# Adaptive-norm transformer layer with paged forgetting and sparse attention

A Trainium2 kernel in Tile, and a series of changes to it. Each change is traced through the code, then its result is given.

`first_stage` compresses cached key and value pages over 64 turns, while the norms, the adaptive-modulation chunks and the forget-gate sums are slipped between turns through the `todo` lists. In each turn `rows_turn` transposes a quarter of a reordered page pair on TensorE and splits it into high and low F32R parts, and `cmp_hidden` multiplies these by split weights into PSUM banks. `link` chains every matmul and transpose of this stage, up to the end of its loop, in the order of the code, whereas other engines' ready work may be reordered. Buffers come from tagged slots: `"ro"` has four, `"big"` three, `"x"` two and the PSUM tag `"acc"` two, and a tile holds its slot from its first write until its last access. Later stages project, attend, mix branches and run the MLP.

## The kernel

This version passes the check below. Parts that the changes do not touch are left out, as marked.

~~~python
from contextlib import ExitStack, nullcontext
import concourse.bass as bass
import concourse.tile as tile
from concourse import mybir
F32 = mybir.dt.float32
F32R = mybir.dt.float32r
BF16 = mybir.dt.bfloat16
I32 = mybir.dt.int32
AF = mybir.ActivationFunctionType
OP = mybir.AluOpType
AX = mybir.AxisListType
P = 128
D = 1024
NK = D // P
SEQ = 512
NB = 8
NS = 64
NT = SEQ + NS
HALF = NT // 2
TOK = 2080
DFF = 4096
NPHYS = 160
EPS = 1e-6
NEG = -1.0e30
LOW = -3.0e38
C_FQ, C_FK, C_FV, C_FF, C_NQ, C_CK, C_SK, C_SV, C_WK, C_WV, C_NG = (
    0, 512, 640, 768, 776, 1288, 1544, 1672, 1800, 1928, 2056)
TILES = [(0, 128), (128, 128), (256, 128), (384, 128), (512, 64)]
def dram(ap, offset, pattern):
    return bass.AP(tensor=ap.tensor, offset=ap.offset + offset, ap=pattern)
def three(a, b):
    return ((a[0], b[0]), (a[1], b[0]), (a[0], b[1]))
class Step:
    def __init__(self, tc, I, O):
        self.tc, self.nc, self.I, self.O = tc, tc.nc, I, O
        self.turn = 0
        self.chain = None
        self.paged = []
        self.top = ExitStack()
        self.const = self.pool("const", self.top)
        self.keep = self.pool("keep", self.top)
        self.ps = self.top.enter_context(tc.tile_pool(name="ps", bufs=1, space=bass.MemoryType.PSUM))
        self.small = self.pool("small", self.top, bufs=2)
    def pool(self, name, ctx, bufs=1, **kw):
        return ctx.enter_context(self.tc.tile_pool(name=name, bufs=bufs, reuse_waits="tile", **kw))
    def bank(self, tag, bufs, name):
        return self.ps.tile([P, 512], F32, tag=tag, bufs=bufs, name=name)
    def trb(self, name):
        return self.bank("tr", 2, name)
    def mmb(self, name):
        return self.bank("mm", 4, name)
    def accb(self, name):
        return self.bank("acc", 2, name)
    def mm(self, out, a, b, start, stop):
        self.link(self.nc.tensor.matmul(out, a, b, start=start, stop=stop, skip_group_check=True))
    def tr(self, out, in_):
        n = in_.shape[0]
        self.link(self.nc.tensor.transpose(out, in_, self.identF[:n, :n]))
    def link(self, ins):
        if self.chain:
            self.tc.add_manual_dep(ins.ins, self.chain, mybir.DependencyInfo(
                mybir.DependencyClass.NoSync, mybir.DependencyReason.DATA), reason="order")
        if self.chain is not None:
            self.chain = ins.ins.name
    def tt(self, out, a, b, op):
        self.nc.vector.tensor_tensor(out, a, b, op=op)
# ... lines 67 to 71 left out
    def stt(self, out, a, s, b, op0, op1):
        self.nc.vector.scalar_tensor_tensor(out, a, s, b, op0=op0, op1=op1)
    def act(self, out, in_, f=AF.Copy, **kw):
        self.nc.scalar.activation(out, in_, f, **kw)
    def cp(self, out, in_):
        self.nc.vector.tensor_copy(out, in_)
# ... lines 78 to 86 left out
    def split(self, h, l, x, eng=None):
        self.act(h, x)
        (eng or self.nc.vector).tensor_tensor(l, x, h.bitcast(F32), op=OP.subtract)
    def rsqrt(self, out, ss, inv):
        sh = list(out.shape)
        tag = "_".join(map(str, sh[1:]))
        x, h, t = [self.small.tile(sh, F32, tag=f"nt{a}{tag}", name=f"nt{a}{self.turn}") for a in "xht"]
        i = self.small.tile(sh, I32, tag=f"nti{tag}", name=f"nti{self.turn}")
        self.turn += 2
        self.ts(x, ss, inv, EPS, OP.mult, OP.add)
        self.ts(h, x, -0.5, None, OP.mult)
        self.ts(i, x.bitcast(I32), 1, None, OP.logical_shift_right)
        self.ts(i, i, -1.0, float(0x5F3759DF), OP.mult, OP.add)
        y = i.bitcast(F32)
        for n in range(3):
            self.tt(t, y, y, OP.mult)
            self.tt(t, t, h, OP.mult)
            self.stt(out, t, 1.5, y, OP.add, OP.mult)
            y = out
# ... lines 106 to 108 left out
    def by_page(self, b, pieces):
        nc = self.nc
        for p in range(16):
            with self.tc.issue_after(self.paged[-16]) if len(self.paged) >= 16 else nullcontext():
                n = nc.sync.value_load(self.ptp[0:1, 16 * b + p:16 * b + p + 1], min_val=0, max_val=NPHYS - 1)
                page = self.I["cache_nsa_kv"][0, bass.ds(n, 1)].rearrange("o (q c) e g d -> (o q) c (e g d)", q=8)
                for t, cs, es in pieces:
                    ins = nc.sync.dma_start(t[8 * p:8 * p + 8], page[:, cs, es])
                self.paged.append(ins.ins)
    def stream(self, pool, src, shape, tag, uid, raws=2, bufs=2, parts=2):
        nc = self.nc
        wh = pool.tile(shape, F32R, tag=tag + "h", bufs=bufs, name=f"{tag}h{uid}")
        wl = pool.tile(shape, F32R, tag=tag + "l", bufs=bufs, name=f"{tag}l{uid}")
        n = shape[1] // parts
        for i in range(parts):
            s = slice(n * i, n * i + n)
            raw = pool.tile([P, n] + shape[2:], F32, tag=tag + "r", bufs=raws, name=f"{tag}r{uid}_{i}")
# ... lines 126 to 130 left out
    def cols(w, c0, n):
        v = w[0, :, c0:c0 + n].rearrange("(k p) c -> p k c", p=P)
        return lambda s: [((slice(None),), v[:, s])]
    def const_tile(self, name, shape, dt=F32):
        t = self.const.tile(shape, dt, name=name)
        setattr(self, name, t)
        return t
    def field(self, name, ops):
        t = self.const.tile([P, 1], I32, name=name + "_i")
# ... lines 140 to 145 left out
    def page_rows(self, pe):
        nc, I, ts, cp, c = self.nc, self.I, self.ts, self.cp, self.const_tile
        ptr = pe.tile([16, NB], I32, name="ptr")
        nc.sync.dma_start(ptr, dram(I["page_table"], 0, [[1, 16], [16, NB]]))
        nc.sync.dma_start(c("ptp", [1, P], I32), I["page_table"].rearrange("b n -> (b n)")[None, :])
        pgi = pe.tile([16, P], I32, name="pgi")
        nc.gpsimd.iota(pgi, pattern=[[1, 16], [0, 8]], base=0, channel_multiplier=-1)
        nc.gpsimd.iota(c("pidx", [P, 1], I32), pattern=[[0, 1]], base=0, channel_multiplier=1)
        nc.gpsimd.iota(c("jp", [P, P], I32), pattern=[[1, P]], base=0, channel_multiplier=-1)
        pgs = pe.tile([16, P], F32, name="pgs")
        ts(pgs, pgi, 0.0, None, OP.is_equal)
        self.field("t_row", [(OP.bitwise_and, 7)])
        ptf = pe.tile([16, NB], F32, name="ptf")
        cp(ptf, ptr)
        b0 = self.trb("b0")
        self.mm(b0[:, 0:NB], pgs, ptf, True, True)
        cp(c("pt", [P, NB], I32), b0[:, 0:NB])
        self.ck_idx = c("ck_idx", [P, NB], I32)
        ts(self.ck_idx, self.pt, 8.0, self.t_row, OP.mult, OP.add)
        self.tok_idx = c("tok_idx", [P, 2, 16, NB], I32)
        for j in range(16):
            ts(self.tok_idx[:, 0, j, :], self.ck_idx, 32.0, float(2 * j), OP.mult, OP.add)
        ts(c("identF", [P, P]), self.jp, 0.0, None, OP.is_equal)
        self.nsa_rows = I["cache_nsa_kv"].rearrange("o n t (h e) g d -> (o n t h) (e g d)", h=2)
        self.fox_rows = I["cache_fox_kv"].rearrange("o n (q t) e g d -> (o n q) (t e g d)", q=32)
        self.lf_rows = I["cache_fox_logf"].rearrange("o n (q t) h -> (o n q) (t h)", q=8)
    def constants(self):
        nc, I, ts, cp, c = self.nc, self.I, self.ts, self.cp, self.const_tile
        gains = c("gains", [8, P])
        pos = c("pos", [32, P])
        chan = c("chan", [64, P])
        for i, n in enumerate("kv"):
            nc.scalar.dma_start(pos[16 * i:16 * i + 16], I[f"cmp_pos_{n}"].rearrange("o (j c) d -> (o j) (c d)", c=2))
        nc.scalar.dma_start(chan[0:48], I["b_ada"].rearrange("o (j p) -> (o j) p", p=P))
        nc.scalar.dma_start(chan[48:56], I["norm1_g"].rearrange("o (j p) -> (o j) p", p=P))
        nc.scalar.dma_start(chan[56:64], I["norm2_g"].rearrange("o (j p) -> (o j) p", p=P))
        for i, n in enumerate(["fox_qn_g", "nsa_qn_g", "nsa_kn_cmp_g"]):
            nc.scalar.dma_start(gains[i:i + 1].rearrange("o (a d) -> o a d", a=2),
                                dram(I[n], 0, [[64, 1], [0, 2], [1, 64]]))
        b1 = self.trb("b1")
        self.tr(b1[:, 72:104], pos)
        self.tr(b1[:, 8:72], chan)
        self.tr(b1[:, 0:3], gains[0:3])
        cp(c("posT", [P, 32]), b1[:, 72:104])
        cp(c("chT", [P, 64]), b1[:, 8:72])
        gcol = c("gcol", [P, 3])
        ts(gcol[:, 0:2], b1[:, 0:2], 0.125, None, OP.mult)
        cp(gcol[:, 2:3], b1[:, 2:3])
    def late_constants(self):
        nc, I, ts, c, jp, field = self.nc, self.I, self.ts, self.const_tile, self.jp, self.field
        for j in range(16):
            ts(self.tok_idx[:, 1, j, :], self.ck_idx, 32.0, float(2 * j + 1), OP.mult, OP.add)
        self.q_idx = c("q_idx", [P, 4, NB], I32)
        for h in range(4):
            ts(self.q_idx[:, h, :], self.ck_idx, 4.0, float(h), OP.mult, OP.add)
        nc.vector.memset(c("ones", [P, P]), 1.0)
        field("prow", [])
        field("p_hi", [(OP.arith_shift_right, 3)])
        field("p63", [(OP.bitwise_and, 63)])
        field("p31", [(OP.bitwise_and, 31)])
        field("g_row", [(OP.bitwise_and, 63), (OP.arith_shift_right, 5)])
        h_row = field("h_row", [(OP.bitwise_and, 63), (OP.arith_shift_right, 3)])
        sl = c("slope_i", [P, 1], I32)
        ts(sl, h_row, -1.0, 126.0, OP.mult, OP.add)
        ts(sl, sl, 23, None, OP.logical_shift_left)
        self.slope = sl.bitcast(F32)
        kgain = c("kgain", [P, 3, 64])
        for i, n in enumerate(["fox_kn_g", "nsa_kn_slc_g", "nsa_kn_win_g"]):
            nc.scalar.dma_start(kgain[:, i, :], dram(I[n], 0, [[0, P], [1, 64]]))
        nc.scalar.dma_start(c("bfox", [P, 8]), dram(I["b_fox_f"], 0, [[0, P], [1, 8]]))
        ts(c("identB", [P, P], BF16), jp, 0.0, None, OP.is_equal)
        ts(c("diagB", [P, P], BF16), jp, 0.0, NEG, OP.is_gt, OP.mult)
        ts(c("triU", [P, P]), jp, 0.0, None, OP.is_ge)
    def ada_start(self, pl):
        nc = self.nc
        c9 = pl.tile([9, D], F32, tag="ro", bufs=4, name="c9")
        nc.sync.dma_start(c9[0:1], self.I["c_prompt"])
        nc.sync.dma_start(c9[1:9], self.I["c_sample"])
        c9t = pl.tile([9, D], F32, tag="ro", bufs=4, name="c9t")
        self.act(c9t, c9, AF.Tanh, scale=0.5)
        self.stt(c9t, c9t, 1.0, c9, OP.add, OP.mult)
        self.cT = self.adw[:, 4736:4992].rearrange("p (k r) -> p k r", k=NK)
        nc.vector.memset(self.cT, 0.0)
        bc = self.trb("bc")
        for k in range(NK):
            self.tr(bc[:, 16 * k:16 * k + 9], c9t[:, P * k:P * k + P])
        self.ts(self.cT[:, :, 0:9], bc[:, 0:128].rearrange("p (k r) -> p k r", r=16)[:, :, 0:9], 0.5, None, OP.mult)
    def ada_load(self, ch, w):
        self.nc.sync.dma_start(w, self.I["w_ada"][0, :, 256 * ch:256 * ch + 256].rearrange("(k p) e -> p k e", p=P))
    def ada(self, ch, w, part, s):
        nc, cT, modT = self.nc, self.cT, self.modT
        pb = self.mmb(f"ada{ch}")
# ... lines 238 to 247 left out
    def ada_first_load(self, pe, ch):
        w = self.adas[ch] = pe.tile([P, NK, 256], F32, tag="big", bufs=3, name=f"wada{ch}")
        self.ada_load(ch, w)
    def ada_first(self, pe, ch):
        self.ada(ch, self.adas[ch], pe.tile([P, 256], F32, tag="adap", bufs=2, name=f"adap{ch}"),
                 pe.tile([P, 2, 9], F32, tag="adas", bufs=2, name=f"adas{ch}"))
    def ada_later(self, n=1):
        a = self.adw
        for ch in range(self.adn, min(self.adn + n, 24)):
            e = ch % 2
            w = a[:, 2048 * e:2048 * e + 2048].rearrange("p (k c) -> p k c", k=NK)
            self.ada_load(ch, w)
            self.ada(ch, w, a[:, 4096 + 256 * e:4352 + 256 * e],
                     a[:, 4608 + 18 * e:4626 + 18 * e].rearrange("p (j r) -> p j r", j=2))
        self.adn = min(self.adn + n, 24)
    def cmp_raw(self, pe, kv):
        n = "kv"[kv]
        raw = pe.tile([P, 16, P], F32, tag="big", bufs=3, name=f"w1raw{n}")
        self.nc.sync.dma_start(raw, self.I[f"cmp_w1_{n}"][0].rearrange("(j p) h -> p j h", p=P))
        self.w1raw.append(raw)
    def cmp_weights(self, pl):
        r1 = self.keep.tile([P, 5 * D], F32R, tag="r1", bufs=1, name="w1hlk")
        w1 = [r1[:, 0:4 * D].rearrange("p (e j h) -> p e j h", e=2, j=16),
              pl.tile([P, 2, 16, P], F32R, name="w1hlv")]
        self.cmpw = [(w[:, 0], w[:, 1]) for w in w1]
        for i in (0, 2, 1, 3):
            for kv in range(2):
                s = slice(4 * i, 4 * i + 4)
                self.split(w1[kv][:, 0, s], w1[kv][:, 1, s], self.w1raw[kv][:, s])
        self.ring = []
        for i in range(3):
            xh = pl.tile([P, 514], F32R, name=f"xh{i}") if i else r1[:, 4 * D:4 * D + 514]
            xl = pl.tile([P, 514], F32R, name=f"xl{i}")
            self.nc.vector.memset(xh[:, 512:514].bitcast(F32), 0.0)
            self.nc.vector.memset(xl[:, 512:514].bitcast(F32), 0.0)
            self.ring.append((xh, xl))
    def cmp_second(self):
        self.w2 = []
        for n in "kv":
            w2 = self.keep.tile([P, 64], F32, name=f"w2{n}")
            w2r = self.keep.tile([P, 64], F32, name=f"w2raw{n}")
            self.nc.scalar.dma_start(w2r, self.I[f"cmp_w2_{n}"][0])
            self.ts(w2, w2r, 0.5, None, OP.mult)
            self.w2.append(w2)
    def cmp_bias(self, pe):
        self.cmpb = self.keep.tile([P, 2], F32, name="cmpb")
        pb = self.mmb("posb")
        for kv in range(2):
            for j in range(4):
                for i in range(4):
                    n = 16 * kv + 4 * j + i
                    self.mm(pb[32 * i:32 * i + 32, P * kv:P * kv + P], self.posT[:, n:n + 1].to_broadcast([P, 32]),
                            self.w1raw[kv][:, 4 * j + i, :], j == 0, j == 3)
        part = pe.tile([P, 256], F32, tag="adap", bufs=2, name="posp")
        self.act(part, pb[:, 0:256])
        tb = self.trb("posbt")
        for kv in range(2):
            self.tr(tb[:, P * kv:P * kv + P], part[:, P * kv:P * kv + P])
        self.nc.vector.tensor_reduce(self.cmpb, tb[:, 0:256].rearrange("p (k i r) -> p k r i", k=2, i=4)[:, :, 0, :],
                                     axis=AX.X, op=OP.add)
    def silu2(self, pool, hb, W, bias, tag, uid):
        xb = pool.tile([P, W], F32, tag=tag + "x", name=f"{tag}x{uid}")
        self.act(xb, hb, AF.Identity, bias=bias)
        th = pool.tile([P, W], F32, tag=tag + "t", bufs=2, name=f"{tag}t{uid}")
# ... lines 312 to 314 left out
    def rms_cols(self, pool, ob, n, G, tag, uid):
        ov = ob[:n, 0:64 * G].rearrange("p (g d) -> p g d", d=64)
        sq = pool.tile([P, G, 64], F32, tag=tag + "q", name=f"{tag}q{uid}")
        self.act(sq[:n], ov, AF.Square)
        ss = self.small.tile([P, G], F32, tag=tag + "s", name=f"{tag}s{uid}")
        self.nc.vector.tensor_reduce(ss[:n], sq[:n], axis=AX.X, op=OP.add)
        rs = self.small.tile([P, G], F32, tag=tag + "r", name=f"{tag}r{uid}")
        self.rsqrt(rs[:n], ss[:n], 1.0 / 64)
        kn = pool.tile([P, G, 64], F32, tag=tag + "n", name=f"{tag}n{uid}")
        self.tt(kn[:n], ov, rs[:n, :, None].to_broadcast([n, G, 64]), OP.mult)
        return kn
    BY_PAGE = (2, 3, 6)
    def cmp_pages(self, pe, b):
        self.cpg[b] = pe.tile([P, 16, 256], F32, tag="cpg", bufs=2, name=f"cpg{b}")
        self.by_page(b, [(self.cpg[b], slice(0, 16), slice(0, 256))])
    def cmp_load(self, pe, n):
        i, q = n // 4, n % 4
        rs = []
        for b in (2 * i, 2 * i + 1):
            if b in self.BY_PAGE:
                rs.append(self.cpg[b][:, 4 * q:4 * q + 4])
                continue
            r = pe.tile([P, 4, 256], F32, tag="craw", bufs=4, name=f"craw{b}_{q}")
            for c in range(4):
                self.gather(r[:, c, :], self.nsa_rows, self.tok_idx[:, 0, 4 * q + c, b:b + 1])
            rs.append(r)
        self.raws[n] = rs
    def cmp_order(self, pl, n):
        self.ros[n] = []
        for e, r in enumerate(self.raws.pop(n)):
            o = pl.tile([P, 2, 2, 4, 64], F32, tag="ro", bufs=4, name=f"ro{n}_{e}")
            self.cp(o.rearrange("p e g c d -> p c e g d"), r.rearrange("p c (e g d) -> p c e g d", e=2, g=2))
            self.ros[n].append(o)
    def rows_turn(self, u):
        n, j, kv = u // 4, (u // 2) % 8, u % 2
        xh, xl = self.ring[u % 3]
        tb = self.trb(f"ct{u}")
        for s in range(2):
            for g in range(2):
                self.tr(tb[:, P * (2 * s + g):P * (2 * s + g) + P],
                        self.ros[n][s][:, kv, g, 2 * (j % 2):2 * (j % 2) + 2, :].rearrange("p c d -> p (c d)"))
        self.split(xh[:, 0:512], xl[:, 0:512], tb)
    def cmp_hidden(self, u):
        i, j, kv = u // 16, (u // 2) % 8, u % 2
        if u % 16 == 0:
            self.hid[i] = [(self.accb if i % 2 else self.mmb)(f"hid{i}{e}") for e in range(2)]
        wh, wl = self.cmpw[kv]
        n = 6 * j
        for w, x in three((wh, wl), self.ring[u % 3]):
            for half in range(2):
                self.mm(self.hid[i][kv], w[:, 8 * half + j, :], x[:, half:half + 512], n == 0, n == 47)
                n += 1
    def cmp_act(self, pl, i):
        self.ths = [self.silu2(pl, self.hid[i][kv], 512, self.cmpb[:, kv:kv + 1], "cs", f"{i}{kv}") for kv in range(2)]
    def cmp_out(self, pl, i, kv):
        ob = self.mmb(f"co{i}{kv}")
        for s in range(4):
            self.mm(ob[:, 64 * s:64 * s + 64], self.ths[kv][:, P * s:P * s + P], self.w2[kv], True, True)
        if kv == 0:
            self.kn = self.rms_cols(pl, ob, P, 4, "kn", f"{i}")
        else:
            self.cp(self.vc[:, 2 * i:2 * i + 2, :], ob[:, 0:256].rearrange("p (b e) -> p b e", b=2))
    def cmp_keys(self, i):
        tb = self.trb(f"kct{i}")
        for j in range(2):
            self.tr(tb[:, P * j:P * j + P], self.kn[:, 2 * j:2 * j + 2, :].rearrange("p g d -> p (g d)"))
        self.act(self.kcT[:, 2 * i:2 * i + 2, :], tb[:, 0:256].rearrange("p (b n) -> p b n", b=2),
                 scale=self.gcol[:, 2:3])
    def first_stage(self, pl, pe, hf):
        nc = self.nc
        self.chain = ""
        self.w1raw, self.cpg, self.raws, self.ros, self.hid, self.adas = [], {}, {}, {}, {}, {}
        xs = []
        def load_x():
            k = len(xs)
            xs.append(pe.tile([P, D], F32, tag="x", bufs=2, name=f"x{k}"))
            nc.sync.dma_start(xs[k][:TILES[k][1]], self.x_rows(k))
        def norm(k):
            self.norm_tile(xs[k], 0, k, xs[k], hf, junk=pl.tile([P, D], BF16, tag="csx", name=f"sq{k}"))
# ... lines 394 to 396 left out
        self.cmp_raw(pe, 0)
        load_x()
        self.cmp_raw(pe, 1)
        self.ada_start(pl)
        self.constants()
        self.cmp_weights(pl)
        self.cmp_second()
        load_x()
        self.cmp_bias(pe)
        norm(0)
        self.cmp_pages(pe, 2)
        ada = [4, 0, 5, 1, 6, 2, 7, 3]
        todo = {u: [] for u in range(64)}
        for k in range(4):
            todo[1 + 4 * k] += [lambda k=k: norm(k + 1)]
        for k in range(3):
            todo[2 * k] += [load_x]
        for k in range(8):
            todo[4 * k] += [lambda k=k: self.ada_first_load(pe, ada[k])]
            todo[7 + 4 * k] += [lambda k=k: self.ada_first(pe, ada[k])]
        todo[1] += [lambda: self.cmp_pages(pe, 3)]
        todo[8] += [self.late_constants]
        todo[32] += [lambda: self.cmp_pages(pe, 6)]
        todo[36] += [lambda: self.forget_load(pe)]
        todo[50] += [lambda: self.forget_sums(pe)]
        for k in range(4):
            todo[40 + 3 * k] += [lambda k=k: self.modulate(0, hf, range(2 * k, 2 * k + 2))]
        todo[52] += [lambda: nc.sync.dma_start(self.hfd, hf)]
        for i in range(3):
            todo[16 * i + 15] += [lambda i=i: self.cmp_act(pl, i)]
            todo[16 * i + 18] += [lambda i=i: self.cmp_out(pl, i, 0)]
            todo[16 * i + 19] += [lambda i=i: self.cmp_out(pl, i, 1)]
            todo[16 * i + 22] += [lambda i=i: self.cmp_keys(i)]
        self.cmp_order(pl, 0)
        self.rows_turn(0)
        for u in range(64):
# ... lines 433 to 435 left out
            if u % 4 == 1 and n + 1 < 16:
                self.cmp_order(pl, n + 1)
            if u + 1 < 64:
                self.rows_turn(u + 1)
            self.cmp_hidden(u)
            for f in todo[u]:
                f()
        self.chain = None
        self.cmp_act(pl, 3)
        for kv in range(2):
            self.cmp_out(pl, 3, kv)
        self.cmp_keys(3)
    def forget_load(self, pa):
        self.lf = [pa.tile([P, NB, 16, 8], F32, tag="big", bufs=3, name=f"lf{i}") for i in range(2)]
        for b in range(NB):
            self.gather(self.lf[0][:, b].rearrange("p c h -> p (c h)"), self.lf_rows, self.ck_idx[:, b:b + 1])
    def forget_sums(self, pa):
        nc, sc = self.nc, self.lf
        triS = pa.tile([P, 256], F32, tag="adap", bufs=2, name="triS")[:, 0:P]
        self.ts(triS, self.jp, 0.0, None, OP.is_lt)
        fl = lambda t, a, e: t[:, :, a:e, :].rearrange("p b c h -> p b (c h)")
        for i, sh in enumerate((1, 2, 4, 8)):
            cur, nxt = sc[i % 2], sc[(i + 1) % 2]
            self.tt(fl(nxt, 0, 16 - sh), fl(cur, 0, 16 - sh), fl(cur, sh, 16), OP.add)
            self.cp(fl(nxt, 16 - sh, 16), fl(cur, 16 - sh, 16))
        cur = sc[0]
        tot = pa.tile([P, NB, 8], F32, name="tot")
        self.cp(tot, cur[:, :, 0, :])
        xb = self.mmb("xsuf")
        self.mm(xb[:, 0:64], triS, tot.rearrange("p b h -> p (b h)"), True, True)
        self.cp(tot, xb[:, 0:64].rearrange("p (b h) -> p b h", h=8))
        self.tt(self.Dt[:, :, 0:15, :], cur[:, :, 1:16, :], tot[:, :, None, :].to_broadcast([P, NB, 15, 8]), OP.add)
        self.cp(self.Dt[:, :, 15, :], tot)
    def norm_tile(self, sq, n, i, x, hf, junk=None):
        t0, m = TILES[i]
        ss = self.small.tile([P, 1], F32, tag="nss", name=f"nss{n}_{i}")
        self.act((sq if junk is None else junk)[:m], x[:m], AF.Square, accum_out=ss[:m])
        rs = self.small.tile([P, 1], F32, tag="nrs", name=f"nrs{n}_{i}")
        self.rsqrt(rs[:m], ss[:m], 1.0 / D)
        self.ts(sq[:m], x[:m], rs[:m], None, OP.mult)
        for h in range(2):
            tb = self.trb(f"nt{n}_{i}{h}")
            for k in range(4):
                self.tr(tb[:, P * k:P * k + m], sq[:m, 512 * h + P * k:512 * h + P * k + P])
            self.copy(hf[:, 4 * h:4 * h + 4, t0:t0 + m], tb.rearrange("p (k t) -> p k t", k=4)[:, :, 0:m])
    def modulate(self, n, hf, ks=range(NK)):
        mod = self.modT
        if ks[0] == 0:
            self.coef = self.keep.tile([P, NK, 9], F32, tag="coef", bufs=1, name=f"coef{n}")
        coef = self.coef
        a, e = ks[0], ks[-1] + 1
        self.stt(coef[:, a:e], mod[:, 24 * n + 8 + a:24 * n + 8 + e, :], 1.0,
                 self.chT[:, 48 + 8 * n + a:48 + 8 * n + e, None].to_broadcast([P, e - a, 9]), OP.add, OP.mult)
        shift = mod[:, 24 * n:24 * n + 8, :]
        for k in ks:
            v = hf[:, k, 0:SEQ]
            self.ts(v, v, coef[:, k, 0:1], shift[:, k, 0:1], OP.mult, OP.add)
            s = hf[:, k, SEQ:NT].rearrange("p (b t) -> p b t", t=8)
            self.tt(s, s, coef[:, k, 1:9, None].to_broadcast([P, NB, 8]), OP.mult)
            self.tt(s, s, shift[:, k, 1:9, None].to_broadcast([P, NB, 8]), OP.add)
    def split_rows(self, hf, hH, hL):
        for k in range(NK):
            self.split(hH[:, k], hL[:, k], hf[:, k])
    def split_pack(self, h2, x, eng=None):
        self.act(h2[:, 0:NT], x)
        for o, n, i in ((NT + NS, SEQ, 0), (NT, NS, SEQ)):
            (eng or self.nc.vector).tensor_tensor(h2[:, o:o + n], x[:, i:i + n], h2[:, i:i + n].bitcast(F32),
                                                  op=OP.subtract)
    def fold(self, out, x, t):
        self.act(t, x[NS:P])
        self.tt(out, x[0:NS], t, OP.add)
    def rows_mm(self, pb, i, n, terms, c0=0):
        if i < 4:
            h, l = slice(P * i, P * i + P), slice(NT + NS + P * i, NT + NS + P * i + P)
            todo = [(a[:, s], w) for a, (wh, wl) in terms for s, w in ((h, wh), (l, wh), (h, wl))]
        else:
            todo = [(a[:, SEQ:SEQ + P], w) for a, ws in terms for w in ws]
        for c, (a, w) in enumerate(todo):
            self.mm(pb[:, 0:n], a, w, c == 0, c == len(todo) - 1)
    def zc(self, c0, n):
        return self.zF[:, :, c0:c0 + n] if c0 < C_NQ else self.zN[:, :, c0 - C_NQ:c0 - C_NQ + n]
    def zv(self, i, c0, n):
        return self.zc(c0, n)[:, i] if i < 4 else self.zS[:, c0:c0 + n]
    def project(self, pw, ci, c0, n, h2, between=()):
        w = self.stream(pw, self.cols(self.I["w_in"], c0, n), [P, NK, n], "win", ci, raws=3)
        for i, (t0, m) in enumerate(TILES):
            pb = self.mmb(f"z{ci}_{i}")
            self.rows_mm(pb, i, n, [(h2[k], (w[0][:, k, :], w[1][:, k, :])) for k in range(NK)])
# ... lines 524 to 530 left out
    def head_norm(self, pz, uid, c0, nh, gain=None):
        nc = self.nc
        ss = self.small.tile([P, 5, nh], F32, tag=f"hss{nh}", name=f"hss{uid}")
        rs = self.small.tile([P, 5, nh], F32, tag=f"hrs{nh}", name=f"hrs{uid}")
        nc.vector.memset(ss[64:128, 4, :], 1.0)
        for i, (t0, m) in enumerate(TILES):
            if pz is None:
                sq = self.r1[:, TOK + 1056 + 512 * (i % 2):TOK + 1056 + 512 * (i % 2) + 64 * nh].rearrange(
                    "p (h d) -> p h d", d=64)
            else:
                sq = pz.tile([P, nh, 64], F32, tag="zsq", bufs=2, name=f"zsq{uid}{i}")
            self.act(sq[:m], self.zv(i, c0, 64 * nh)[:m].rearrange("p (h d) -> p h d", d=64), AF.Square)
            nc.vector.tensor_reduce(ss[:m, i], sq[:m], axis=AX.X, op=OP.add)
        self.rsqrt(rs, ss, 1.0 / 64)
        zp = self.zc(c0, 64 * nh).rearrange("p i (h d) -> p i h d", d=64)
# ... lines 546 to 562 left out
    def log_sigmoid(self, pz):
        nc, lf3 = self.nc, self.logf
        for i, (t0, m) in enumerate(TILES):
            self.tt(lf3[:m, i, :], self.zv(i, C_FF, 8)[:m], self.bfox[:m], OP.add)
        nc.vector.memset(lf3[64:128, 4, :], 0.0)
        e, u, l1, d = [pz.tile([P, 40], F32, name=f"ls{i}") for i in range(4)]
# ... lines 569 to 573 left out
        self.act(l1, u, AF.Ln)
        self.stt(d, u, -1.0, e, OP.add, OP.subtract)
        nc.vector.reciprocal(u, u)
        self.tt(d, d, u, OP.mult)
# ... lines 578 to 603 left out
    def cmp_prompt_a(self, pk, pc):
        nc = self.nc
        self.khH = pk.tile([P, 2, 32], F32R, name="khH")
        self.khL = pk.tile([P, 2, 32], F32R, name="khL")
        self.pvc = pk.tile([64, P], F32, name="pvc")
# ... lines 609 to 620 left out
    def cmp_prompt_b(self, pk, pc):
        hb = self.mmb("phid")
        for jj in range(4):
            ws = []
            for n_ in "kv":
                w1 = pk.tile([P, 4, P], F32, tag="w1", bufs=4, name=f"pw1{n_}{jj}")
# ... lines 627 to 640 left out
    def cmp_prompt_d(self, pc):
# ... lines 642 to 646 left out
        self.pvs = pc.tile([32, P], F32, name="pvs")
        self.cp(self.pvs, ob[:32, 128:256])
        self.pkn = self.rms_cols(pc, ob, 32, 2, "pn", "")
    def cmp_prompt_e(self, pc):
        tb = self.trb("pkct")
        self.tr(tb[:, 0:32], self.pkn[:32].rearrange("p g d -> p (g d)"))
        kt = pc.tile([P, 32], F32, name="pkt")
# ... lines 654 to 665 left out
    OFF = [0, 128, 384, 768, 1280]
    def prompt_attention(self, pk, pn, pp):
        self.kpos = pn.tile([P, SEQ], F32, name="kpos")
        self.iota(self.kpos, [[1, SEQ]])
        cpos = pn.tile([P, 32], F32, name="cpos")
        self.iota(cpos, [[16, 32]], base=31)
        self.cm = cm = pn.tile([P, 4, 32], F32, name="cm")
        self.iota(cm, [[P, 4], [-16, 32]], base=-31, mult=1)
        cneg = pn.tile([P, 4, 32], F32, name="cneg")
        self.ts(cneg, cm, 0.0, NEG, OP.is_lt, OP.mult)
        self.ts(cm, cm, 0.0, None, OP.is_ge)
        self.cbias = pn.tile([P, 8, 4, 32], F32, name="cbias")
# ... lines 678 to 683 left out
        for br, r in [(br, r) for r in range(4) for br in ("slc", "win")] + [("fox", r) for r in range(4)]:
# ... lines 685 to 699 left out
            E = [None, None]
            E[0] = self.scores(pp, br, r, 0, q[0, e], kst[br][0], rows[0])
            if prev:
# ... lines 703 to 706 left out
                T = [self.turn_over(pp, pbr, pr, 0, pE[0][0])]
# ... lines 708 to 711 left out
            if (br, r) == ("win", 0):
                self.head_norm(pn, "fq", C_FQ, 8)
                self.sample_q(self.bdF, C_FQ, 0)
                self.oT = self.keep.tile([P, 8, NT], F32, tag="r1", bufs=1, name="oT")
# ... lines 716 to 723 left out
    def decay(self, pp):
# ... lines 725 to 728 left out
        self.ncum = pp.tile([P, 4, 8], F32, name="ncum")
        self.ts(self.ncum, cb[:, 0:32].rearrange("p (i h) -> p i h", i=4), -1.0, None, OP.mult)
    def kstack(self, pp, br, c0, tag="kst"):
# ... lines 732 to 735 left out
        for g in range(2):
            lo = slice(64 * g, 64 * g + 64)
            hi = slice(64 - 64 * g, 128 - 64 * g)
            h = pp.tile([P, SEQ], F32R, tag=tag, bufs=4, name=f"kh{br}{g}")
            l = pp.tile([P, SEQ], F32R, tag=tag, bufs=4, name=f"kl{br}{g}")
# ... lines 741 to 746 left out
    def qstack(self, pp, which, c0, gi, rp, early=False):
        st = {}
        for g in range(2):
# ... lines 750 to 752 left out
            tmp = (self.r1[:, TOK:TOK + SEQ] if early else
                   self.pp.tile([P, SEQ], F32, tag="qtmp", bufs=1, name=f"qtmp{which}{rp}{g}"))
            self.act(tmp, tb, scale=self.gcol[:, gi:gi + 1])
            for e in range(2):
                lo = slice(64 * e, 64 * e + 64)
                hi = slice(64 - 64 * e, 128 - 64 * e)
                s = pp.tile([P, SEQ], F32R, tag="qst", bufs=4, name=f"qst{which}{rp}{g}{e}")
# ... lines 760 to 763 left out
    def bias_row(self, pp, which, h):
        t = pp.tile([P, SEQ], F32, tag="brow", bufs=4, name=f"brow{which}{h}")
# ... lines 766 to 773 left out
    def scores(self, pp, br, r, g, q, kst, row):
# ... lines 775 to 777 left out
        E = pp.tile([P, 1280], F32, tag="S", bufs=4, name=f"S{u}")
        nm, den = [self.small.tile([P, 4], F32, tag=t, bufs=4, name=f"{t}{u}") for t in ("nm", "den")]
        for i in range(4):
            n = P * (i + 1)
            S = E[:, OFF[i]:OFF[i + 1]]
# ... lines 783 to 793 left out
    def scale(self, br, r, g, E, den):
# ... lines 795 to 797 left out
        for i in range(4):
            S = E[:, self.OFF[i]:self.OFF[i + 1]]
            self.ts(S, S, den[:, i:i + 1], None, OP.mult)
    def turn_over(self, pp, br, r, g, E):
        T = []
        for ks in ((0,), (1,), (2, 3)):
# ... lines 804 to 809 left out
            t = pp.tile([P, 512], F32, tag="PT", bufs=6, name=f"PT{br}{r}{g}{ks[0]}")
# ... lines 811 to 834 left out
    def cmp_heads(self, pp, r):
        nc = self.nc
        s = pp.tile([P, 2, 4, 32], F32, tag="cS", bufs=2, name=f"cS{r}")
        sv = s.rearrange("p g i n -> p (g i) n")
        mx = self.small.tile([P, 8], F32, tag="cmx", name=f"cmx{r}")
        den = self.small.tile([P, 2, 4], F32, tag="cden", name=f"cden{r}")
# ... lines 841 to 851 left out
        w = pp.tile([P, 4, 2, 32], F32, tag="cP", bufs=1, name=f"cP{r}")
# ... lines 853 to 855 left out
    def cmp_turn(self, pp, r, w):
# ... lines 857 to 859 left out
        T = pp.tile([64, SEQ], F32, tag="cT", bufs=2, name=f"cT{r}")
        self.copy(T, tb[:64, :])
        return T
    def sample_prepare(self, sq, s1):
        nc, gate, slope = self.nc, self.gate, self.slope
        ji = s1.tile([P, P], F32, name="ji")
        self.iota(ji, [[1, P]])
        self.E = sq.tile([P, 8, 64], F32R, name="E")
        ei = s1.tile([P, 8, 8, 8], F32, name="ei")
        self.iota(ei, [[8, 8], [1, 8], [0, 8]])
        self.ts(self.E.rearrange("p c n -> p (c n)"), ei.rearrange("p c h t -> p (c h t)"), self.p63, None, OP.is_equal)
        self.bhot = sq.tile([32, 4, P], BF16, name="bhot")
        bi = s1.tile([32, 4, 32, 4], F32, name="bi")
# ... lines 873 to 875 left out
        cpos = s1.tile([P, 127], F32, name="scpos")
        self.iota(cpos, [[16, 127]], base=31 - 2048)
        rc = s1.tile([P, 127], F32, name="rc")
# ... lines 879 to 884 left out
        pc = s1.tile([P, 4, P], F32, name="pc")
        pcv = pc[:, :, 0:127]
        cmx = s1.tile([P, 4], F32, name="cmx")
        cdn = s1.tile([P, 4], F32, name="cdn")
# ... lines 889 to 898 left out
        self.pcT = sq.tile([P, 4, P], F32, name="pcT")
        self.act(self.pcT[:127], tb[:127].rearrange("p (i n) -> p i n", i=4))
        hs_i = s1.tile([P, 1], I32, name="hs_i")
        self.ts(hs_i, self.pidx, 5, 3, OP.arith_shift_right, OP.logical_shift_left)
        hs_f = s1.tile([P, 1], F32, name="hs_f")
        self.cp(hs_f, hs_i)
        self.tt(hs_f, hs_f, self.t_row, OP.add)
        R = s1.tile([P, 32], F32, name="R")
# ... lines 907 to 910 left out
        pad = s1.tile([P, 132], F32, name="pad")
# ... lines 912 to 914 left out
        imp = s1.tile([P, 32], F32, name="imp")
# ... lines 916 to 921 left out
        low = s1.tile([P, 30, 30], F32, name="low")
        self.iota(low, [[-1, 30], [1, 30]])
        self.ts(low, low, 0.0, None, OP.is_lt)
        cnt = s1.tile([P, 30, 30], F32, name="cnt")
        eq = s1.tile([P, 30, 30], F32, name="eq")
# ... lines 927 to 930 left out
        rank = s1.tile([P, 30], F32, name="rank")
        nc.vector.tensor_reduce(rank, cnt, axis=AX.X, op=OP.add)
        sel = s1.tile([P, 32], F32, name="sel")
        nc.vector.memset(sel, 0.0)
        self.ts(sel[:, 1:31], rank, 13.0, NEG, OP.is_ge, OP.mult)
        Xp = s1.tile([P, NB, 64], F32, name="Xp")
        xi = s1.tile([P, NB, 2, 4, 8], F32, name="xi")
# ... lines 938 to 942 left out
        self.selT = sq.tile([32, NB, 64], BF16, name="selT")
        self.cp(self.selT, pb[:32, :].rearrange("p (b n) -> p b n", b=NB))
        Tm = s1.tile([NS, 8], F32, name="Tm")
        self.ts(Tm, ji[:NS, 0:8], self.t_row[:NS], None, OP.is_equal)
        Eb = s1.tile([NS, 8], F32, name="Eb")
        self.ts(Eb, ji[:NS, 0:8], self.p_hi[:NS], None, OP.is_equal)
        self.GA = sq.tile([P, NB], F32, name="GA")
        self.GB = sq.tile([P, NB], F32, name="GB")
# ... lines 951 to 953 left out
        for x, row in enumerate((64, 64, 0)):
            lx = s1.tile([NS, 8, 8], F32, name=f"lx{x}")
# ... lines 956 to 960 left out
        tri8 = s1.tile([NS, NS], F32, name="tri8")
        sb_ = s1.tile([NS, NB, 8], F32, name="sb_")
# ... lines 963 to 966 left out
        ncn = s1.tile([NS, 8, 8], F32, name="ncn")
# ... lines 968 to 970 left out
        tmask = s1.tile([P, NB, 8], F32, name="tmask")
        self.iota(tmask, [[0, 8], [1, 8]])
        tramp = s1.tile([P, NB, 8], F32, name="tramp")
# ... lines 974 to 976 left out
        nbf = s1.tile([NS, NB, 8], F32, name="nbf")
        self.tt(nbf, tb[:NS, 0:NS].rearrange("p (b t) -> p b t", t=8), tmask[:NS], OP.add)
        self.nbA = sq.tile([P, NB, NB, 8], F32, name="nbA")
        self.nbW = sq.tile([NS, NB, NB, 8], F32, name="nbW")
# ... lines 981 to 986 left out
        wv = s1.tile([NS, 4, P], F32, name="wv")
        self.iota(wv, [[1, 4], [4, P]])
        self.rw = sq.tile([NS, SEQ], F32, name="rw")
        wvf = wv.rearrange("p c n -> p (c n)")
        wm = s1.tile([NS, SEQ], F32, name="wm")
# ... lines 992 to 994 left out
    def sample_load(self, sp, b, hf):
        nc = self.nc
        fr, sr = self.rows.setdefault(b, ([], []))
        for h in (2 * hf, 2 * hf + 1):
            f = sp.tile([P, 4, 256], F32, tag="fr", bufs=8, name=f"fr{b}{h}")
            self.gather(f.rearrange("p c e -> p (c e)"), self.fox_rows, self.q_idx[:, h, b:b + 1])
            fr += [f[:, c] for c in range(4)]
        s = sp.tile([P, 8, 256], F32, tag="sr", bufs=4, name=f"sr{b}{hf}")
# ... lines 1003 to 1008 left out
        wr = sp.tile([P, 4, 256], F32, tag="wr", bufs=2, name=f"wr{b}")
# ... lines 1010 to 1012 left out
    def sample_attention(self, sp):
        nc = self.nc
        ramp = sp.tile([P, 4, 4, P], F32, name="ramp")
# ... lines 1016 to 1018 left out
        blk = sp.tile([P, 2, 64], F32, name="blk")
        self.iota(blk, [[1, 2], [0, 64]])
        self.ts(blk, blk, self.g_row, None, OP.is_equal)
        selA = sp.tile([P, 64], F32, name="selA")
        selB = sp.tile([P, 64], F32, name="selB")
        jj = sp.tile([P, 64], F32, name="jj")
        self.iota(jj, [[1, 64]])
        k32 = sp.tile([P, 1], F32, name="k32")
# ... lines 1027 to 1047 left out
    def sample_scores(self, sp, b, half, ramp):
# ... lines 1049 to 1053 left out
        if half == 0:
            DH = sp.tile([P, 2, 2, 64], F32R, tag="DH", bufs=2, name=f"DH{b}")
# ... lines 1056 to 1062 left out
            DT = sp.tile([P, 2, P], F32R, tag="DT", bufs=2, name=f"DT{b}")
            self.cp(DT, tb[:, 0:256].rearrange("p (a n) -> p a n", a=2))
            S = [sp.tile([P, 512], F32, tag="S", bufs=8, name=f"sS{b}{i}") for i in range(4)]
            SN = sp.tile([P, NS], F32, tag="SN", bufs=2, name=f"sN{b}")
            SW = sp.tile([NS, 576], F32, tag="SW", bufs=2, name=f"sW{b}")
            mx = small.tile([P, 8], F32, tag="smx", name=f"smx{b}")
            scl = small.tile([P, 2], F32, tag="sscl", bufs=3, name=f"sscl{b}")
            self.soft[b] = S, SN, SW, scl, mx, DT
        S, SN, SW, scl, mx, DT = self.soft[b]
        for i in (2 * half, 2 * half + 1):
            ks = []
            for src, tag in ((fr, "fk"), (sr, "sk")):
# ... lines 1075 to 1077 left out
                k = sp.tile([P, 512], F32, tag=tag, bufs=2, name=f"{tag}t{b}{i}")
# ... lines 1079 to 1094 left out
        wk = sp.tile([P, 512], F32, tag="wk", bufs=1, name=f"wkt{b}")
# ... lines 1096 to 1106 left out
        m2 = small.tile([P, 2], F32, tag="sm2", name=f"sm2{b}")
        den = small.tile([P, 2], F32, tag="sden", name=f"sden{b}")
# ... lines 1109 to 1112 left out
        dn = small.tile([P, 5], F32, tag="sdn", name=f"sdn{b}")
# ... lines 1114 to 1123 left out
    def sample_values(self, sp, b, half, blk, selA, selB, acc):
# ... lines 1125 to 1130 left out
        for i in (2 * half, 2 * half + 1):
# ... lines 1132 to 1134 left out
            T = sp.tile([P, 4, P], F32, tag="pT", bufs=2, name=f"spT{b}{i}")
# ... lines 1136 to 1147 left out
        T = sp.tile([P, 512], F32, tag="pT", bufs=2, name=f"spT{b}w")
# ... lines 1149 to 1156 left out
        OA = sp.tile([P, 2, P], F32, tag="OA", bufs=1, name=f"OA{b}")
# ... lines 1158 to 1162 left out
    def mix_part(self, pq, hH, hL, mix2):
        nc, I = self.nc, self.I
        oH = pq.tile([P, 8, NT], F32R, name="oH")
        oL = pq.tile([P, 8, NT], F32R, name="oL")
# ... lines 1167 to 1176 left out
        for e in range(NK):
            m = []
            for x in range(2):
                mg = self.stream(pq, self.cols(I["w_in"], TOK + D * x + P * e, P), [P, NK, P], "wm", f"{x}_{e}", parts=1)
                br = self.stream(pq, br_src(x, e), [P, 4, P], "wb", f"{x}_{e}", parts=1)
                t = pq.tile([P, NT], F32, tag="mgt", bufs=2, name=f"mgt{e}{x}")
# ... lines 1183 to 1201 left out
    def gate_rows(self, pool, j0, scale, uid):
        gx = pool.tile([P, NK, NB, 8], F32, tag="gx", bufs=1, name=f"gx{uid}")
        for k in range(NK):
            self.cp(gx[:, k], self.modT[:, j0 + k, 1:9, None].to_broadcast([P, NB, 8]))
        gp = pool.tile([P, D], F32, name=f"gp{uid}")
        gs = pool.tile([NS, D], F32, name=f"gs{uid}")
# ... lines 1208 to 1217 left out
    def out_part(self, pw, mix2, x2, hf):
# ... lines 1219 to 1222 left out
        for i, (t0, m) in enumerate(TILES):
            g = gp if i < 4 else gs
            for q in range(4):
# ... lines 1226 to 1228 left out
                t = pw.tile([P, 256], F32, tag="wot", bufs=2, name=f"wot{q}_{i}")
                if i < 4:
                    self.tt(t, pb[:, 0:256], g[:, c0:c0 + 256], OP.mult)
                else:
                    self.fold(t[:m], pb[:, 0:256], pw.tile([NS, 256], F32, tag="fold", bufs=2, name=f"fold{q}"))
                    self.tt(t[:m], t[:m], g[:m, c0:c0 + 256], OP.mult)
                self.tt(x2[:m, i, c0:c0 + 256], x2[:m, i, c0:c0 + 256], t[:m], OP.add)
            self.norm_tile(pw.tile([P, D], F32, tag="nsq", bufs=1, name=f"nsq{i}"), 1, i, x2[:, i], hf)
    def mlp(self, pf, hH, hL, x2, acc):
        nc, I, O = self.nc, self.I, self.O
        gp, gs = self.gate_rows(pf, 40, 1.0, "2")
        NBLK = DFF // 512
        def up(blk):
            us = []
            for q in range(4):
                w = self.stream(pf, self.cols(I["w_up"], 512 * blk + P * q, P), [P, NK, P], "wu", f"{blk}{q}", parts=1)
                u = pf.tile([P, NT], F32, tag="u", bufs=1, name=f"u{blk}{q}")
                u2 = pf.tile([P, 2 * NT], F32R, tag="u2", bufs=5, name=f"u2{blk}{q}")
# ... lines 1247 to 1259 left out
        for blk in range(NBLK):
# ... lines 1261 to 1267 left out
            for i, (t0, m) in enumerate(TILES):
                for hf in range(2):
# ... lines 1270 to 1276 left out
                    if blk == NBLK - 1:
                        if i == 4:
                            self.fold(acc[:NS, i, cs], acc[:, i, cs],
                                      pf.tile([NS, 512], F32, tag="fold", bufs=2, name=f"fold{hf}"))
# ... lines 1281 to 1285 left out
    def run(self):
        nc, I, O, keep = self.nc, self.I, self.O, self.keep
        self.modT = keep.tile([P, 48, 9], F32, name="modT")
        self.gate = keep.tile([P, 5, 24], F32, name="gate")
        self.logf = keep.tile([P, 5, 8], F32, name="logf")
        octx = ExitStack()
        op = self.pool("op", octx)
        self.kcT = op.tile([P, NB, P], F32, name="kcT")
        self.vc = op.tile([P, NB, P], F32, name="vc")
        self.Dt = op.tile([P, NB, 16, 8], F32, name="Dt")
        self.bdF = op.tile([P, NB, 2, 4, 8], F32, name="bdF")
        self.bdN = op.tile([P, NB, 2, 4, 8], F32, name="bdN")
        self.knT = op.tile([P, 3, NS], F32, name="knT")
        self.vnew = op.tile([NS, 3, P], F32, name="vnew")
        self.adw = keep.tile([P, 5 * D], F32, tag="r2", bufs=1, name="adw")
# ... lines 1301 to 1307 left out
        self.zF = self.pool("zf", zctx, side="right").tile([P, 4, C_NQ], F32, name="zF")
        self.zN = self.pool("zn", zctx).tile([P, 4, TOK - C_NQ], F32, name="zN")
        self.r1 = keep.tile([P, 5 * D], F32, tag="r1", bufs=1, name="r1w")
# ... lines 1311 to 1313 left out
        with ExitStack() as c:
            pw, pc, ph = [self.pool(n, c, side="right") for n in ("pw", "pc", "ph")]
            h2 = []
            for k in range(NK):
                h2.append(ph.tile([P, 2 * NT], F32R, name=f"h2_{k}"))
# ... lines 1319 to 1360 left out
        with ExitStack() as c:
            hf = keep.tile([P, NK, NT], F32, tag="r2", bufs=1, name="hf1b")
# ... lines 1363 to 1372 left out
        mix2 = pm.tile([P, NK, 2 * NT], F32R, name="mix2")
        with ExitStack() as c:
            pq = self.pool("pq", c)
            hH = pq.tile([P, NK, NT], F32R, name="hH2")
            hL = pq.tile([P, NK, NT], F32R, name="hL2")
            self.split_rows(hf, hH, hL)
            self.mix_part(pq, hH, hL, mix2)
        x2 = keep.tile([P, 5, D], F32, tag="r1", bufs=1, name="x2")
        hf = keep.tile([P, NK, NT], F32, tag="r2", bufs=1, name="hf2")
# ... lines 1382 to 1386 left out
        with ExitStack() as c:
            pf = self.pool("pf", c)
            hH = pf.tile([P, NK, NT], F32R, name="hH3")
            hL = pf.tile([P, NK, NT], F32R, name="hL3")
            self.modulate(1, hf)
            self.split_rows(hf, hH, hL)
            acc = keep.tile([P, 5, D], F32, tag="r2", bufs=1, name="acc")
            self.mlp(pf, hH, hL, x2, acc)
        self.top.close()
    def x_rows(self, i):
        t0, m = TILES[i]
        return self.I["x_prompt"][0, t0:t0 + m] if i < 4 else self.I["x_sample"].rearrange("b t d -> (b t) d")
def body(tc, I, O):
    Step(tc, I, O).run()
OUTS = [
# ... lines 1402 to 1407 left out
INS = ["x_prompt", "x_sample", "cache_fox_kv", "cache_fox_logf", "cache_nsa_kv", "state_win_kv", "page_table",
# ... lines 1409 to 1411 left out
TC = dict(schedule_with_timeline_sim=True)
def kernel(**inputs):
# ... lines 1414 to 1418 left out
    for name in INS:
        a = np.ascontiguousarray(inputs[name])
        arrays[f"in_{name}"] = a
        I[name] = nc.dram_tensor(f"in_{name}", a.shape, mybir.dt.from_np(a.dtype), kind="ExternalInput").ap()
    for name, shape in OUTS:
        O[name] = nc.dram_tensor(f"out_{name}", shape, F32, kind="ExternalOutput").ap()
# ... lines 1425 to 1429 left out
~~~

## The check

Each version is built for the chip and then run in the instruction-level simulator with its race detector on. The run must end, and the outputs must be finite and agree with the reference within bounds. A version can fail by a data race (a PSUM bank conflict among them), a semaphore race, a deadlock, NaN or inf, wrong values, a read of memory that it has not written, or a refusal by the build. The simulator fills memory that was never written with NaN and refuses most reads of bytes that still belong to an earlier tile. Tile gives a tile its slot at its first write; tiles of one tag take their slots in the order in which the code first writes them, while other ready work may be reordered; a deadlock over slots is found when the kernel is built.

## Change 1, to the kernel above

~~~diff
--- before.py
+++ after.py
@@ -34,6 +34,7 @@
     def __init__(self, tc, I, O):
         self.tc, self.nc, self.I, self.O = tc, tc.nc, I, O
         self.turn = 0
+        self.splits = []
         self.chain = None
         self.paged = []
         self.top = ExitStack()
@@ -86,7 +87,7 @@
                             allow_small_or_imprecise_dtypes=True)
     def split(self, h, l, x, eng=None):
         self.act(h, x)
-        (eng or self.nc.vector).tensor_tensor(l, x, h.bitcast(F32), op=OP.subtract)
+        self.splits.append((eng or self.nc.vector).tensor_tensor(l, x, h.bitcast(F32), op=OP.subtract).ins)
     def rsqrt(self, out, ss, inv):
         sh = list(out.shape)
         tag = "_".join(map(str, sh[1:]))
@@ -390,43 +391,49 @@
             xs.append(pe.tile([P, D], F32, tag="x", bufs=2, name=f"x{k}"))
             nc.sync.dma_start(xs[k][:TILES[k][1]], self.x_rows(k))
         def norm(k):
-            self.norm_tile(xs[k], 0, k, xs[k], hf, junk=pl.tile([P, D], BF16, tag="csx", name=f"sq{k}"))
+            self.norm_tile(xs[k], 0, k, xs[k], hf, junk=pl.tile([P, D], F32, tag="ro", bufs=4, name=f"sq{k}"))
         self.page_rows(pe)
         self.cmp_load(pe, 0)
         self.cmp_load(pe, 1)
+        self.ada_start(pl)
         self.cmp_raw(pe, 0)
         load_x()
         self.cmp_raw(pe, 1)
-        self.ada_start(pl)
         self.constants()
         self.cmp_weights(pl)
         self.cmp_second()
         load_x()
+        ada = [4, 0, 5, 1, 6, 2, 7, 3]
+        self.ada_first_load(pe, 4)
         self.cmp_bias(pe)
         norm(0)
         self.cmp_pages(pe, 2)
-        ada = [4, 0, 5, 1, 6, 2, 7, 3]
+        self.ada_first_load(pe, 0)
+        self.cmp_pages(pe, 3)
         todo = {u: [] for u in range(64)}
+        for k, u in enumerate((3, 20, 24, 28)):
+            todo[u] += [lambda k=k: norm(k + 1)]
+        for k, u in enumerate((4, 12, 21)):
+            todo[u] += [load_x]
+        for k, u in enumerate((5, 13, 22, 27, 29, 32)):
+            todo[u] += [lambda k=k: self.ada_first_load(pe, ada[k + 2])]
+        for k, u in enumerate((8, 14, 21, 26, 29, 32, 38, 42)):
+            todo[u] = [lambda k=k: self.ada_first(pe, ada[k])] + todo[u]
+        todo[33] += [lambda: self.cmp_pages(pe, 6)]
+        todo[37] += [lambda: self.forget_load(pe)]
+        todo[56] += [lambda: self.forget_sums(pe)]
         for k in range(4):
-            todo[1 + 4 * k] += [lambda k=k: norm(k + 1)]
-        for k in range(3):
-            todo[2 * k] += [load_x]
-        for k in range(8):
-            todo[4 * k] += [lambda k=k: self.ada_first_load(pe, ada[k])]
-            todo[7 + 4 * k] += [lambda k=k: self.ada_first(pe, ada[k])]
-        todo[1] += [lambda: self.cmp_pages(pe, 3)]
-        todo[8] += [self.late_constants]
-        todo[32] += [lambda: self.cmp_pages(pe, 6)]
-        todo[36] += [lambda: self.forget_load(pe)]
-        todo[50] += [lambda: self.forget_sums(pe)]
-        for k in range(4):
-            todo[40 + 3 * k] += [lambda k=k: self.modulate(0, hf, range(2 * k, 2 * k + 2))]
+            todo[44 + 2 * k] += [lambda k=k: self.modulate(0, hf, range(2 * k, 2 * k + 2))]
         todo[52] += [lambda: nc.sync.dma_start(self.hfd, hf)]
         for i in range(3):
             todo[16 * i + 15] += [lambda i=i: self.cmp_act(pl, i)]
             todo[16 * i + 18] += [lambda i=i: self.cmp_out(pl, i, 0)]
             todo[16 * i + 19] += [lambda i=i: self.cmp_out(pl, i, 1)]
             todo[16 * i + 22] += [lambda i=i: self.cmp_keys(i)]
+        def late():
+            with self.tc.issue_after(self.splits[-1]):
+                self.late_constants()
+        todo[8] += [late]
         self.cmp_order(pl, 0)
         self.rows_turn(0)
         for u in range(64):
~~~

The change reschedules `first_stage`: `ada_start`, the `x` and `ada` loads, norms and modulation move, the norm's junk goes to tag `"ro"`, and `late_constants` is issued after the latest recorded split. Two things are to be checked: whether each junk tile finds a `"ro"` slot whose release does not wait on later chained transposes, and whether each `"big"` tile's slot is released by work ordered before its waiters.

`cmp_order(n + 1)` runs when `u % 4 == 1`, and pair `n` is last read by `rows_turn(4n + 3)`, chained in turn `4n + 2`. Norm 0's junk is the third tile of the tag, behind `c9` and `c9t`, so it waits for no slot. The later norms stand at turns 3, 20, 24 and 28, each behind its turn's `rows_turn`. At these turns only pairs 1, 5, 6 and 7 are live. Two of four `"ro"` slots are therefore released by transposes chained earlier, and a junk tile, which nothing reads, frees its slot with its own activation.

The `"big"` order is two `w1raw` tiles, chunks 4, 0, 5, 1, 6, 2, 7, 3, then `lf`. `cmp_bias` makes the last `w1raw` reads before chunks 0 and 5 load. Chunks 1, 6, 2, 7 and 3 load at turns 13, 22, 27, 29 and 32; the tiles three places earlier are used at turns 8, 14, 21, 26 and 29. `lf0` at 37 follows chunk 2's use at 32, and `lf1`, first written at 56, follows chunk 7's at 38. The `x` loads at 4, 12 and 21 follow norms 0, 1 and 2. Every release precedes its waiter. The split that `late_constants` follows at turn 8 is that of `rows_turn(9)`, traced earlier, which needs none of these constants.

Verdict: it passes the check.

Result: the version passed the check.

## Change 2, on top of change 1

~~~diff
--- before.py
+++ after.py
@@ -391,7 +391,7 @@
             xs.append(pe.tile([P, D], F32, tag="x", bufs=2, name=f"x{k}"))
             nc.sync.dma_start(xs[k][:TILES[k][1]], self.x_rows(k))
         def norm(k):
-            self.norm_tile(xs[k], 0, k, xs[k], hf, junk=pl.tile([P, D], F32, tag="ro", bufs=4, name=f"sq{k}"))
+            self.norm_tile(xs[k], 0, k, xs[k], hf, junk=pl.tile([P, D], BF16, tag="csx", name=f"sq{k}"))
         self.page_rows(pe)
         self.cmp_load(pe, 0)
         self.cmp_load(pe, 1)
~~~

The change puts the junk output of `norm` back into a BF16 tile of tag `"csx"`, keeping the rescheduled `first_stage`. Two things are to be checked: whether the single `"csx"` slot, shared with the `xb` tiles of `silu2`, is released before each later norm by work that its own transposes do not hold back, and whether `ss` from `accum_out` is independent of the junk's dtype.

The `"csx"` tiles are written in this order: the junk of norm 0 before the loop, norm 1 at turn 3, two `xb` in `cmp_act` at turn 15, norms 2, 3 and 4 at turns 20, 24 and 28, then `xb` pairs again from turn 31. Nothing reads a junk tile, since `self.ts(sq[:m], x[:m], rs[:m], None, OP.mult)` takes `xs[k]`; its slot returns when the `AF.Square` activation ends. The turn-15 `xb` come from `hid[0]`, whose last matmuls are in `cmp_hidden(15)`, and what `silu2` makes reaches TensorE through `self.ths` in `cmp_out` at turns 18 and 19. All TensorE work in this is chained before norm 2's transposes at turn 20, so no release waits on a later norm.

The junk is 1024 BF16 elements, 2048 bytes, as is an `xb` of 512 F32. The sum goes to `ss`, a separate F32 tile. The Trainium skill, "ScalarE activation tables: per-element evaluation and per-set limits", states that the accumulator adds the fp32 results. Rounding of the discarded junk never enters `ss`, which alone feeds `rsqrt`.

Verdict: it passes the check.

Result: the version passed the check.

## Change 3, to the kernel above

~~~diff
--- before.py
+++ after.py
@@ -402,6 +402,8 @@
         self.cmp_weights(pl)
         self.cmp_second()
         load_x()
+        ada = [4, 0, 5, 1, 6, 2, 7, 3]
+        self.ada_first_load(pe, 4)
         self.cmp_bias(pe)
         norm(0)
         self.cmp_pages(pe, 2)
~~~

The change adds `self.ada_first_load(pe, 4)` before `cmp_bias`, while the loop over `todo` still loads chunk 4 at turn 0. Two things are to be checked: whether the three `"big"` slots can serve the extra `wada4` tile, which nothing reads, without a circular wait, and whether `ada_first` reads the tile that `self.adas[4]` holds after the second load.

The `"big"` tiles are now first written in the order `w1rawk`, `w1rawv`, the new `wada4`, then in the loop chunks 4, 0, 5, 1, 6, 2, 7, 3 at turns 0, 4, up to 28. The new tile has one access, the DMA of `ada_load`, so its slot returns when that DMA has landed. The two `w1raw` tiles are last read by the splits of `cmp_weights` and the matmuls of `cmp_bias`, all traced before turn 0. The second `wada4` thus waits on nothing chained later. In the loop, chunk `ada[k]` loads at turn `4k`, and its `ada_first` runs at `4k + 7`. At a load, chunk `ada[k - 2]` has been used at turn `4k - 1` and only `ada[k - 1]` is still live, so three slots suffice. `forget_load` at turn 36 follows the last use at 35.

`ada_first_load` stores `self.adas[ch]` on each call. The load at turn 0 rebinds entry 4, and `self.ada_first` at turn 7 passes that second tile, whose full `[P, NK, 256]` extent its own DMA wrote. Its values are those of chunk 4.

Verdict: it passes the check.

Result: the version passed the check.

## Change 4, to the kernel above

~~~diff
--- before.py
+++ after.py
@@ -390,7 +390,7 @@
             xs.append(pe.tile([P, D], F32, tag="x", bufs=2, name=f"x{k}"))
             nc.sync.dma_start(xs[k][:TILES[k][1]], self.x_rows(k))
         def norm(k):
-            self.norm_tile(xs[k], 0, k, xs[k], hf, junk=pl.tile([P, D], BF16, tag="csx", name=f"sq{k}"))
+            self.norm_tile(xs[k], 0, k, xs[k], hf, junk=pl.tile([P, D], F32, tag="ro", bufs=4, name=f"sq{k}"))
         self.page_rows(pe)
         self.cmp_load(pe, 0)
         self.cmp_load(pe, 1)
~~~

The change moves the junk output of `norm` from a BF16 tile of tag `"csx"` to an F32 tile of tag `"ro"`. Two things are to be checked: whether the junk of `norm(1)` at turn 1 gets one of four `"ro"` slots without waiting on a `rows_turn` chained after its transposes, and whether `cmp_order` can still obtain its two `"ro"` tiles each time.

The `"ro"` tag has four slots, first written in the order `c9`, `c9t`, the junk `sq0`, the pair of `cmp_order(0)`, the pair of `cmp_order(1)`, then the junk `sq1`. In turn 1, `cmp_order(1)` and `rows_turn(2)` precede `norm(1)`. The first three tiles are released early, by `stt`, the `bc` transposes and norm 0's activation, so both pairs get slots and all four are then held. `rows_turn(u)` reads pair `u // 4`, so pair 0 is needed until `rows_turn(3)`, called in turn 2, and pair 1 until `rows_turn(7)`.

`sq1` waits for pair 0. The activation that writes `sq1` also produces `ss`, `rsqrt` needs `ss`, `self.ts` needs `rs`, and norm 1's transposes read that result. `link` places those transposes before `rows_turn(3)`, which alone would release pair 0. The circle is closed with zero of four slots free.

`cmp_order` got its two tiles for pairs 0 and 1, but its call at turn 5 lies behind the stopped chain. The build finds a deadlock.

Verdict: it deadlocks.

Result: the version deadlocked.

~~~text
DeadlockException: Deadlock detected!
Tile hssfk_3535 (needed by I-3537, InstMemset from kernel.py::535) is waiting for a slot of tag 'hss2' of pool 'small' (bufs=2); all of that tag's slots are held by hsssk_3089, hsswk_3325.
Tile r1w_2574 (needed by I-2925, InstMemset from kernel.py::615) is waiting for a slot of tag 'r1' of pool 'keep' (bufs=1); all of that tag's slots are held by w1hlk_230.
Tile sq1_577 (needed by I-579, InstActivation from kernel.py::75) is waiting for a slot of tag 'ro' of pool 'pl' (bufs=4); all of that tag's slots are held by ro0_0_504, ro0_1_506, ro1_0_560, ro1_1_562.
Tile craw4_0_1419 (needed by I-1422, InstDMACopy from kernel.py::107) is waiting for a slot of tag 'craw' of pool 'pe' (bufs=4); all of that tag's slots are held by craw0_2_515, craw0_3_800, craw1_2_528, craw1_3_813.
[cut]
~~~

## Change 5, to the kernel above

~~~diff
--- before.py
+++ after.py
@@ -394,6 +394,7 @@
         self.page_rows(pe)
         self.cmp_load(pe, 0)
         self.cmp_load(pe, 1)
+        self.ada_start(pl)
         self.cmp_raw(pe, 0)
         load_x()
         self.cmp_raw(pe, 1)
~~~

The change adds a call of `ada_start` before `cmp_raw(pe, 0)` and keeps the existing call. Two things are to be checked: whether the four `"ro"` slots can hold both pairs of `c9` and `c9t` tiles and still pass on to `norm`-independent users such as `cmp_order`, and whether the second write of `self.cT` is complete and ordered before `ada` reads it.

The two calls first write `"ro"` as `c9`, `c9t`, `c9`, `c9t`, which fills four slots. Each `c9` is last read by `self.stt(c9t, c9t, 1.0, c9, OP.add, OP.mult)`, and each `c9t` by the eight transposes into `bc`. Both sets of transposes are chained before `rows_turn(0)` and need, besides `c9t` and a `"tr"` bank, only `identF`, which `page_rows` has already made. The pair of `cmp_order(0)` therefore takes two of these slots and the pair of `cmp_order(1)` at turn 1 the other two. `cmp_order(2)` at turn 5 follows `rows_turn(3)` in turn 2, the last read of pair 0. The norm's junk stays on `"csx"`, so nothing else enters the tag.

Both calls set `self.cT` to the same columns 4736 to 4991 of `adw`. The second `memset` clears all of them, and the following `self.ts` writes columns 0 to 8 of each 32-wide group from its own `bc` bank, with the same nine rows of `c_prompt` and `c_sample`. The first `ada_first` stands at turn 7, so `ada` is traced after both writes, and the tracked dependence on `adw` makes it read the second, complete value.

Verdict: it passes the check.

Result: the version passed the check.

## Change 6, on top of change 3

~~~diff
--- before.py
+++ after.py
@@ -390,7 +390,7 @@
             xs.append(pe.tile([P, D], F32, tag="x", bufs=2, name=f"x{k}"))
             nc.sync.dma_start(xs[k][:TILES[k][1]], self.x_rows(k))
         def norm(k):
-            self.norm_tile(xs[k], 0, k, xs[k], hf, junk=pl.tile([P, D], BF16, tag="csx", name=f"sq{k}"))
+            self.norm_tile(xs[k], 0, k, xs[k], hf, junk=pl.tile([P, D], F32, tag="ro", bufs=4, name=f"sq{k}"))
         self.page_rows(pe)
         self.cmp_load(pe, 0)
         self.cmp_load(pe, 1)
~~~

The change moves the junk output of `norm` to an F32 tile of tag `"ro"`, on a version that loads `ada` chunk 4 twice. Two things are to be checked: whether the extra `wada4` tile leaves the `"big"` slots free of a circular wait, and whether each norm's `"ro"` slot is released by transposes that the chain places before that norm's own.

The `"big"` tiles begin `w1rawk`, `w1rawv`, the early `wada4`, then chunk 4 again at turn 0. The early `wada4` has no reader and frees its slot when its DMA lands; `cmp_weights` and `cmp_bias`, which end the `w1raw` reads, are traced before the loop. The second `wada4` gets a slot, so this tag starts no circle.

The `"ro"` tag has four slots, written in the order `c9`, `c9t`, junk `sq0`, pair 0, pair 1, junk `sq1`. The first three are freed by `stt`, the `bc` transposes and norm 0's activation. In turn 1, `cmp_order(1)` runs before the `todo` entry `norm(1)`, so pairs 0 and 1 hold all four slots when `sq1` asks for one. Pair 0 is read until `rows_turn(3)`, called in turn 2.

`sq1` is the output of the activation that also gives `ss`; norm 1's transposes wait for it through `rs` and `self.ts`. `link` chains `rows_turn(3)` behind those transposes. So `sq1` waits for pair 0, pair 0 for `rows_turn(3)`, and that for `sq1`: a deadlock.

Verdict: it deadlocks.

Result: the version deadlocked.

~~~text
DeadlockException: Deadlock detected!
Tile hssfk_3537 (needed by I-3539, InstMemset from kernel.py::537) is waiting for a slot of tag 'hss2' of pool 'small' (bufs=2); all of that tag's slots are held by hsssk_3091, hsswk_3327.
Tile r1w_2576 (needed by I-2927, InstMemset from kernel.py::617) is waiting for a slot of tag 'r1' of pool 'keep' (bufs=1); all of that tag's slots are held by w1hlk_230.
Tile sq1_579 (needed by I-581, InstActivation from kernel.py::75) is waiting for a slot of tag 'ro' of pool 'pl' (bufs=4); all of that tag's slots are held by ro0_0_506, ro0_1_508, ro1_0_562, ro1_1_564.
Tile craw4_0_1421 (needed by I-1424, InstDMACopy from kernel.py::107) is waiting for a slot of tag 'craw' of pool 'pe' (bufs=4); all of that tag's slots are held by craw0_2_517, craw0_3_802, craw1_2_530, craw1_3_815.
[cut]
~~~

## Change 7, on top of change 1

~~~diff
--- before.py
+++ after.py
@@ -391,7 +391,7 @@
             xs.append(pe.tile([P, D], F32, tag="x", bufs=2, name=f"x{k}"))
             nc.sync.dma_start(xs[k][:TILES[k][1]], self.x_rows(k))
         def norm(k):
-            self.norm_tile(xs[k], 0, k, xs[k], hf, junk=pl.tile([P, D], F32, tag="ro", bufs=4, name=f"sq{k}"))
+            self.norm_tile(xs[k], 0, k, xs[k], hf, junk=self.accb(f"junk{k}").bitcast(BF16))
         self.page_rows(pe)
         self.cmp_load(pe, 0)
         self.cmp_load(pe, 1)
@@ -399,6 +399,7 @@
         self.cmp_raw(pe, 0)
         load_x()
         self.cmp_raw(pe, 1)
+        self.ada_start(pl)
         self.constants()
         self.cmp_weights(pl)
         self.cmp_second()
~~~

The change writes the junk of `norm` into an `accb` PSUM bank viewed as BF16 and adds a second `ada_start` call. Two things are to be checked: whether ScalarE may write a BF16 output to PSUM here, and whether an `"acc"` bank is available at every norm without waiting on `hid` banks whose matmuls are chained after that norm's transposes.

`self.accb(f"junk{k}").bitcast(BF16)` makes the `AF.Square` activation write 2-byte elements to PSUM. The Trainium skill, "PSUM — Partial Sum Buffer", requires a 4-byte dtype for such writes and says that the back end's verifier checks it. That is a fault, but the verifier sees only a scheduled program, and slots are given during scheduling, so the second place is met first.

The `"acc"` tag has two banks. Junk 0 and junk 1, the latter at turn 3, are unread and free theirs at once. At turn 16 `cmp_hidden` takes both banks for `hid[1]`, since `i % 2` is 1, and writes them at turns 16 and 17. They are read by `cmp_act(pl, 1)` at turn 31, after the matmuls of turns 16 to 31.

`norm(2)` stands at turn 20, and its junk finds zero of two banks free. Its transposes wait for that activation's `ss`. `link` chains `cmp_hidden(21)` to `cmp_hidden(31)` behind those transposes, and `cmp_act(pl, 1)` needs them to release a bank. Junk 2 waits for itself: a deadlock.

Verdict: it deadlocks.

Result: the version deadlocked.

~~~text
DeadlockException: Deadlock detected!
Tile hssfk_3552 (needed by I-3554, InstMemset from kernel.py::543) is waiting for a slot of tag 'hss2' of pool 'small' (bufs=2); all of that tag's slots are held by hsssk_3106, hsswk_3342.
Tile r1w_2591 (needed by I-2942, InstMemset from kernel.py::623) is waiting for a slot of tag 'r1' of pool 'keep' (bufs=1); all of that tag's slots are held by w1hlk_247.
Tile x4_1298 (needed by I-1299, InstDMACopy from kernel.py::392) is waiting for a slot of tag 'x' of pool 'pe' (bufs=2); all of that tag's slots are held by x2_854, x3_1050.
Tile cpg6_1689 (needed by I-1699, InstDMACopy from kernel.py::117) is waiting for a slot of tag 'cpg' of pool 'pe' (bufs=2); all of that tag's slots are held by cpg2_362, cpg3_525.
[cut]
~~~
